# A change to a kernel

A Trainium2 kernel in raw Bass for eight cores. Each change is traced through the code before it is run; then its result is given, and at the end why.

## The inputs

From the reference program:

~~~python
D_MODEL = 2048
BATCH = 1
SEQ = 8192
DEPTH = 1
CHUNK = 128
A_HEADS = 8
A_HEAD_DIM = D_MODEL // A_HEADS
A_WIDTH = A_HEADS * A_HEAD_DIM
POOL_WINDOWS = (2, 4, 8, 16)
B_GROUPS = len(POOL_WINDOWS)
B_GROUP_DIM = D_MODEL // 8
B_WIDTH = B_GROUPS * B_GROUP_DIM
IN_COLS = 2 * A_WIDTH + B_WIDTH + 2 * D_MODEL
FFN_DIM = 5632
CONV_WIDTH = 3
N_MOD = 6
EPS = 1e-6
kernel_name = "hybrid_sgu_pool_convffn_block"
def setup_inputs(seed: int = 0) -> dict:
    key = jax.random.key(seed)
    ks = jax.random.split(key, 24)
    f32 = jnp.float32
    L, D = DEPTH, D_MODEL
    def nrm(k, shape, scale):
        return jax.random.normal(k, shape, f32) * scale
    def gain(k, shape):
        return 1.0 + 0.02 * jax.random.normal(k, shape, f32)
    return {
        "x": jax.random.normal(ks[0], (BATCH, SEQ, D), f32),
        "c": jax.random.normal(ks[1], (BATCH, D), f32),
        "w_ada": nrm(ks[2], (L, D, N_MOD * D), 0.5 * D ** -0.5),
        "b_ada": nrm(ks[3], (L, N_MOD * D), 0.01),
        "g_pre_mix": gain(ks[4], (L, D)),
        "g_post_mix": gain(ks[5], (L, D)),
        "w_in": nrm(ks[6], (L, D, IN_COLS), D ** -0.5),
        "ln_v_g": gain(ks[7], (L, A_WIDTH)),
        "ln_v_b": nrm(ks[8], (L, A_WIDTH), 0.01),
        "w_spatial": nrm(ks[9], (L, A_HEADS, CHUNK, CHUNK), CHUNK ** -0.5),
        "b_spatial": gain(ks[10], (L, A_HEADS, CHUNK)),
        "w_pool": nrm(ks[11], (L, B_GROUPS, B_GROUP_DIM, B_GROUP_DIM), B_GROUP_DIM ** -0.5),
        "pool_scale": gain(ks[12], (L, B_WIDTH)),
        "w_branch_a": nrm(ks[13], (L, A_WIDTH, D), A_WIDTH ** -0.5),
        "w_branch_b": nrm(ks[14], (L, B_WIDTH, D), B_WIDTH ** -0.5),
        "w_out": nrm(ks[15], (L, D, D), D ** -0.5),
        "g_pre_ffn": gain(ks[16], (L, D)),
        "g_post_ffn": gain(ks[17], (L, D)),
        "w_up": nrm(ks[18], (L, D, 2 * FFN_DIM), D ** -0.5),
        "conv_w": nrm(ks[19], (L, CONV_WIDTH, 2 * FFN_DIM), CONV_WIDTH ** -0.5),
        "conv_b": nrm(ks[20], (L, 2 * FFN_DIM), 0.01),
        "w_down": nrm(ks[21], (L, FFN_DIM, D), FFN_DIM ** -0.5),
    }
~~~

## The kernel

This version passes the check below. Parts that the changes do not touch are left out, as marked.

~~~python
import contextlib
import numpy as np
import concourse.bass as bass
import concourse.mybir as mybir
from concourse.bass_utils import run_bass_kernel_spmd
F32 = mybir.dt.float32
BF16 = mybir.dt.bfloat16
AF = mybir.ActivationFunctionType
ALU = mybir.AluOpType
AX = mybir.AxisListType
NCORE = 8
D = 2048
KC = 16
TOK = 1024
TM = 1152
NCH = 9
NE = 1026
FFN = 5632
NG = 4
GB = 11
EPS = 1e-6
POOL_WINDOWS = (2, 4, 8, 16)
V_GPM, V_GQM, V_GPF, V_GQF, V_PS, V_CW, V_CB = 0, 16, 32, 48, 64, 72, 72 + 264
NV = 72 + 264 + 88
UP_PCS = ((0, 512), (512, 512), (1024, 384))
def down_pcs(k):
    return ((0, 640), (640, 640), (1280, 640), (1920, 128)) if k == NG - 1 else ((0, 512), (512, 512), (1024, 512), (1536, 512))
# ... lines 28 to 38 left out
def weight_offsets():
    out = {}
    for name, blocks in weight_layout().items():
        off = 0
        for b in blocks:
            out[(name,) + b] = off
            off += 128 * b[1] * b[3]
        out[name] = off
    return out
class Plan:
    ENGS = ("pe", "act", "dve", "pool", "sp")
    def __init__(self):
        self.q = {e: [] for e in self.ENGS}
        self.cnt = {e: 0 for e in self.ENGS}
        self.waited = {e: {} for e in self.ENGS}
        self.semnames = list(self.ENGS)
    def new_sem(self, name):
        self.cnt[name] = 0
        self.semnames.append(name)
        return name
    def _waits(self, eng, deps):
        for d in deps:
            if d is None:
                continue
            s, v = d
            if v <= 0 or self.waited[eng].get(s, 0) >= v:
                continue
            self.waited[eng][s] = v
            self.q[eng].append(("w", s, v))
    def op(self, eng, fn, deps=(), signal=True):
        self._waits(eng, deps)
        if signal:
            self.cnt[eng] += 1
            self.q[eng].append(("o", fn, eng, 1))
            return (eng, self.cnt[eng])
        self.q[eng].append(("o", fn, None, 0))
        return None
    def dma(self, eng, fn, sem, deps=()):
        self._waits(eng, deps)
        self.cnt[sem] += 16
        self.q[eng].append(("o", fn, sem, 16))
        return (sem, self.cnt[sem])
    def wait(self, eng, deps):
        self._waits(eng, deps)
    def emit(self, block, sems):
        def run(engname, e):
            for it in self.q[engname]:
                if it[0] == "w":
                    e.wait_ge(sems[it[1]], it[2])
                else:
                    ins = it[1](e)
                    if it[2] is not None:
                        ins.then_inc(sems[it[2]], it[3])
# ... lines 92 to 97 left out
        if self.q["pool"]:
            block.gpsimd(lambda e: run("pool", e))
        if self.q["sp"]:
            block.sync(lambda e: run("sp", e))
DEBUG = False
def build_program():
    nc = bass.Bass("TRN2", target_bir_lowering=False)
    dbg = {}
    if DEBUG:
        for nm, n in (("dbg_h", 16 * 1152), ("dbg_vn", 9 * 2048), ("dbg_sg", 16 * 1026), ("dbg_mg", 16 * 1026), ("dbg_q", 8 * 1026)):
            dbg[nm] = nc.dram_tensor(nm, [128, n], BF16, kind="ExternalOutput").ap()
    def din(name, shape, dt=F32):
        return nc.dram_tensor(name, list(shape), dt, kind="ExternalInput").ap()
    xT = din("xT", [D, TM])
    c_col = din("c_col", [128, KC])
    b_ada_fm = din("b_ada_fm", [128, 96])
    vec_fm_d = din("vec_fm", [128, NV])
    ln_rows = din("ln_rows", [2, D])
    bs_exp_d = din("bs_exp", [1, 2048])
    wsT_d = din("wsT", [128, 8 * 128])
    tri_d = din("tri", [128, 128])
    poolA_d = din("poolA", [128, 16 * 128])
    wpool_d = din("wpool", [128, 4 * 2 * 256])
    hmask_d = din("hmask", [128, 1])
    w_off = weight_offsets()
    w_dram = {name: din(name, [w_off[name]]) for name in weight_layout()}
    w_ada, w_in, w_ba, w_bb, w_out, w_up, w_down = ("w_ada", "w_in", "w_branch_a", "w_branch_b", "w_out", "w_up", "w_down")
    outT = nc.dram_tensor("outT", [D, TOK], F32, kind="ExternalOutput").ap()
    P = Plan()
    P.new_sem("dbg")
    def dump(nm, src2d, deps):
        if DEBUG:
            P.dma("sp", lambda e: e.dma_start(out=dbg[nm][:, :], in_=src2d), "dbg", deps=deps)
    for s in ("ring0", "ring1", "ring2", "ring3", "ld", "ldp", "ld2s", "ld2h", "ldc", "xin", "st", "fin", "xp0", "xp1", "xp2"):
        P.new_sem(s)
    with contextlib.ExitStack() as es:
        def sb(name, shape, dt):
            return es.enter_context(nc.sbuf_tensor(name, list(shape), dt))
        R1 = sb("R1", [128, 34848], BF16)
        RC = sb("RC", [128, 16416], BF16)
        RD = sb("RD", [128, 18432], BF16)
        RING = sb("RING", [128, 3 * 8192], BF16)
        SC = sb("SC", [128, 4104], F32)
        ps = es.enter_context(nc.psum_tensor("ps", [128, 4096], F32))
        def bview(reg, off_b, nbytes, dt):
            a = reg[:, off_b // 2:(off_b + nbytes) // 2]
            return a if dt == BF16 else a.bitcast(F32)
        def v3(ap2, k):
            return ap2.rearrange("p (k n) -> p k n", k=k)
        gu = v3(bview(R1, 0, 32832, BF16), 16)
# ... lines 148 to 163 left out
        NACT = GB + 2
        actb = v3(bview(RD, 0, NACT * 2048, BF16), NACT)
        hT = v3(bview(RD, 0, 36864, BF16), 16)
        h2T = ya
# ... lines 168 to 170 left out
        mod_fm = sb("mod_fm", [128, 96], F32)
# ... lines 172 to 174 left out
        gs_m, ggm, gsf, ggf = (derived[:, 0:16], derived[:, 16:32], derived[:, 32:48], derived[:, 48:64])
        ccol = sb("ccol", [128, KC], F32)
        scb = sb("scb", [128, KC], BF16)
        epst = sb("epst", [128, 1], F32)
        hmask = sb("hmask_sb", [128, 1], F32)
# ... lines 180 to 186 left out
        def scv(off, n, dt=F32):
            a = SC[:, off:off + n]
            return a if dt == F32 else a.bitcast(BF16)
        sems = {n: es.enter_context(nc.semaphore(n)) for n in P.semnames}
# ... lines 191 to 193 left out
        def _load(spec, side=None, deps=()):
            w_ap, r0, nk, c0, ncols = spec
            if side is None:
                s = ring_order.pop(0)
                flat, sem, deps = ring_flat[s][:, 0:nk * ncols], "ring%d" % s, ring_free[s]
                ring_free[s] = []
            else:
                s, flat, sem = None, side_flat[side][:, 0:nk * ncols], "ring3"
            dst = flat.rearrange("p (k n) -> p k n", k=nk)
            off = w_off[(w_ap, r0, nk, c0, ncols)]
            src = w_dram[w_ap][off:off + 128 * nk * ncols].rearrange("(p n) -> p n", p=128)
            tok = P.dma("pool", lambda e: e.dma_start(out=flat, in_=src), sem, deps=deps)
            return s, dst, tok
        def load_piece(w_ap, r0, nk, c0, ncols):
            return _load((w_ap, r0, nk, c0, ncols))
        def free_slot(s, tok):
            ring_free[s] = [tok]
            ring_order.append(s)
        bank_free = [[] for _ in range(8)]
        blk_next = [0]
        tm_next = [0]
        def bank(b):
            return ps[:, b * 512:(b + 1) * 512]
        def alloc_blk():
            i = blk_next[0] % 2
            blk_next[0] += 1
            deps = bank_free[3 * i] + bank_free[3 * i + 1] + bank_free[3 * i + 2]
            return i, deps
        def blk_view(i, n):
            return ps[:, 3 * i * 512:(3 * i + 3) * 512].rearrange("p (k n) -> p k n", k=3)[:, :, 0:n]
        def set_blk_free(i, toks):
            for b in range(3):
                bank_free[3 * i + b] = list(toks)
        def alloc_tm():
            b = tm_next[0] % 6
            tm_next[0] += 1
            return b, bank_free[b]
        pe_hooks = []
        def fm_block(lhsTs, rhs_fn, pieces, deps, kdeps=None):
# ... lines 233 to 250 left out
        PCS_H = [(126, 342), (468, 342), (810, 342)]
        PCS_E = [(0, 342), (342, 342), (684, 342)]
        PCS_T = [(0, 512), (512, 512)]
        def all_ad():
            return [("act", P.cnt["act"]), ("dve", P.cnt["dve"]), ("pool", P.cnt["pool"])]
# ... lines 256 to 259 left out
        ldc_all = ("ldc", P.cnt["ldc"])
# ... lines 261 to 275 left out
        for kc in range(KC):
# ... lines 277 to 282 left out
        for kc in range(KC):
# ... lines 284 to 291 left out
            sq_free[b] = [stat_tok]
        def inv_rms(dst, src, deps):
            t_s = P.op("act", lambda e: e.activation(out=dst, in_=src, func=AF.Sqrt, bias=epst[:], scale=1.0), deps=list(deps) + [t_ms])
            return t_s, P.op("dve", lambda e: e.reciprocal(out=dst, in_=dst), deps=[t_s])
        t_s0, t_r0 = inv_rms(v3(rstd0, 3), blk_view(st_i, 384), [stat_tok])
        set_blk_free(st_i, [t_s0])
        mod_tok = [None] * 24
# ... lines 299 to 301 left out
        mod_turn = [None]
        def mod_piece(j):
            s, wt, t_w = load_piece(w_ada, 0, KC, j * 512, 512)
            tok = None
            for kc in range(KC):
                r = kc % 4
                tok = P.op("pe", lambda e, kc=kc, wt=wt, r=r: e.matmul(ps[32 * r:32 * r + 1, 3584:4096], lhsT=scb[:, kc:kc + 1], rhs=wt[:, kc, :],
                                                                       start=(kc < 4), stop=(kc >= KC - 4)),
                           deps=[t_w, t_sc, t_ones, mod_row_free[0]] if kc == 0 else (), signal=(kc == KC - 1))
            free_slot(s, tok)
            t_hi = P.op("dve", lambda e: e.tensor_copy(out=modhl[0][:], in_=ps[:, 3584:4096]), deps=[tok, mod_hl_free[0]])
            t_lo = P.op("dve", lambda e: e.tensor_tensor(out=modhl[1][:], in0=ps[:, 3584:4096], in1=modhl[0][:], op=ALU.subtract), deps=[t_hi])
            mod_row_free[0] = t_lo
            def turn():
                tok = None
                for q in range(4):
                    for i in range(2):
                        tok = P.op("pe", lambda e, q=q, i=i: e.matmul(ps[:, 3072 + q:3072 + q + 1], lhsT=modhl[i][:, q * 128:(q + 1) * 128],
                                                                      rhs=sel4[:, 0:1], start=(i == 0), stop=(i == 1)),
                                   deps=[t_lo, t_ones, mod_col_free[0]] + bank_free[6] if q + i == 0 else (), signal=(q + i == 4))
                mod_hl_free[0] = tok
                t_m = P.op("dve", lambda e, j=j: e.tensor_tensor(out=mod_fm[:, 4 * j:4 * j + 4], in0=ps[:, 3072:3076],
                                                                in1=bada[:, 4 * j:4 * j + 4], op=ALU.add), deps=[tok, ldc_all])
                mod_col_free[0] = t_m
                bank_free[6] = [t_m]
                bank_free[7] = [t_m]
                mod_tok[j] = t_m
            mod_turn[0] = turn
        def mod_finish():
            if mod_turn[0] is not None:
                t = mod_turn[0]
                mod_turn[0] = None
                t()
# ... lines 335 to 341 left out
        for kc in range(KC):
# ... lines 343 to 361 left out
        mod_queue = list(range(8, 24))
        mod_ctr = [0]
        def maybe_mod(every=2, limit=20):
            mod_ctr[0] += 1
            if mod_queue and mod_queue[0] < limit and mod_ctr[0] % every == 0:
                mod_piece(mod_queue.pop(0))
# ... lines 368 to 440 left out
        def evac_copy(i, out3, deps):
            k = evac_rr[0] % 2
            evac_rr[0] += 1
            if k == 0:
                t = P.op("act", lambda e: e.activation(out=out3, in_=blk_view(i, 342), func=AF.Copy), deps=deps)
            else:
                t = P.op("dve", lambda e: e.tensor_copy(out=out3, in_=blk_view(i, 342)), deps=deps)
            set_blk_free(i, [t])
            return t
# ... lines 450 to 571 left out
        hT_dead = st9["last_pe"]
        gates_done = all_ad()
        PN = 342
        t_ggm = P.op("dve", lambda e: e.tensor_tensor(out=ggm, in0=mod_fm[:, 32:48], in1=vec[:, V_GQM:V_GQM + 16], op=ALU.mult),
                     deps=[mod_tok[11], ldc_all])
        t_gsf = P.op("dve", lambda e: e.scalar_tensor_tensor(out=gsf, in0=mod_fm[:, 64:80], scalar=1.0, in1=vec[:, V_GPF:V_GPF + 16],
                                                             op0=ALU.add, op1=ALU.mult), deps=[mod_tok[19], ldc_all])
        def sc_bufs(off, n, count, dt):
            size = n // 2 if dt == BF16 else n
            return [SC[:, off + i * size:off + (i + 1) * size].bitcast(BF16) if dt == BF16 else SC[:, off + i * size:off + (i + 1) * size]
                    for i in range(count)]
        sqm = sc_bufs(0, PN, 4, BF16)
        sqx = sc_bufs(4 * 171, PN, 8, BF16)
        rstd_m, rstd_x = sc_bufs(12 * 171, PN, 2, F32)
        tf = sc_bufs(12 * 171 + 2 * PN, PN, 4, F32)
        sqm_free = [[] for _ in sqm]
        sqx_free = [[] for _ in sqx]
        tf_free = [[] for _ in tf]
        rstd_m_free = list(gates_done)
        rstd_x_free = list(gates_done)
        mix_buf = [part_f32[0], part_f32[2], part_f32[0]]
        x_buf = part_f32[1]
        part_free = {0: gates_done, 2: gates_done}
        x_free = gates_done
        x_tok = [None] * 3
        h2_tok = [None] * 3
        spill_tok = [None] * 3
        later = []
        def run_later(n):
            for _ in range(n):
                if later:
                    later.pop(0)()
        def load_x(t):
            for q in range(2):
                P.dma("sp", lambda e, q=q: e.dma_start(out=x_buf[:, q * 8:(q + 1) * 8, :],
                                                       in_=xT[q * 1024:(q + 1) * 1024, 126 + t * PN:126 + (t + 1) * PN].rearrange("(k p) n -> p k n", p=128)),
                      "xp%d" % t, deps=x_free)
            x_tok[t] = ("xp%d" % t, P.cnt["xp%d" % t])
        def mix_chain(t, m, t_stat):
            t_s, t_r = inv_rms(rstd_m, bank(6)[:, 0:PN], [t_stat, t_ggm] + rstd_m_free)
            bank_free[6] = [t_s]
            xm_tok = []
            state = {}
            def stat2(b, t_sq):
                def go():
                    tok = P.op("pe", lambda e: e.matmul(bank(7)[:, 0:PN], lhsT=ones_bf[:], rhs=sqx[b % 8], start=(b == 0), stop=(b == KC - 1)),
                               deps=[t_sq] + (bank_free[7] if b == 0 else []))
                    sqx_free[b % 8] = [tok]
                    state["tok"] = tok
                return go
            def chunk(b):
                t_a = P.op("dve", lambda e: e.scalar_tensor_tensor(out=m[:, b, :], in0=m[:, b, :], scalar=ggm[:, b:b + 1], in1=rstd_m,
                                                                   op0=ALU.mult, op1=ALU.mult), deps=[t_r])
                t_x = P.op("dve", lambda e: e.tensor_tensor(out=m[:, b, :], in0=m[:, b, :], in1=x_buf[:, b, :], op=ALU.add), deps=[t_a, x_tok[t]])
                xm_tok.append(t_x)
                rstd_m_free[:] = [t_a]
                t_sq = P.op("act", lambda e: e.activation(out=sqx[b % 8], in_=m[:, b, :], func=AF.Square), deps=[t_x] + sqx_free[b % 8])
                return stat2(b, t_sq)
            def spill(q):
                lo = 2 if t == 0 else 0
                return P.dma("sp", lambda e: e.dma_start(out=outT[q * 512:(q + 1) * 512, t * PN + lo - 2:(t + 1) * PN - 2].rearrange("(k p) n -> p k n", p=128),
                                                         in_=m[:, q * 4:(q + 1) * 4, lo:PN]), "st", deps=[xm_tok[-1]])
            def finish():
                t_s2, t_r2 = inv_rms(rstd_x, bank(7)[:, 0:PN], [state["tok"], t_gsf] + rstd_x_free)
                bank_free[7] = [t_s2]
                for b in range(KC):
                    f = b % 4
                    t_a = P.op("dve", lambda e, b=b, f=f: e.scalar_tensor_tensor(out=tf[f], in0=m[:, b, :], scalar=gsf[:, b:b + 1], in1=rstd_x,
                                                                                 op0=ALU.mult, op1=ALU.mult), deps=[t_r2] + tf_free[f])
                    t_h = P.op("act", lambda e, b=b, f=f: e.activation(out=h2T[:, t, b, :], in_=tf[f], func=AF.Identity,
                                                                       bias=mod_fm[:, 48 + b:49 + b], scale=1.0), deps=[t_a, mod_tok[15], part_pe[t]])
                    tf_free[f] = [t_h]
                    rstd_x_free[:] = [t_a]
                if t == 0:
                    t_h = P.op("dve", lambda e: e.tensor_scalar(out=h2T[:, 0, :, 0:2], in0=h2T[:, 0, :, 0:2], scalar1=hmask[:, 0:1], scalar2=None, op0=ALU.mult),
                               deps=[t_h, ldc_all])
                h2_tok[t] = t_h
                part_free[0 if t != 1 else 2] = [t_a, spill_tok[t]]
            def pair(b):
                def go():
                    gos = [chunk(b), chunk(b + 1)]
                    if b % 4 == 2:
                        spill_tok[t] = spill(b // 4)
                    if b == KC - 2:
                        x_free[:] = [xm_tok[-1]]
                        if t < 2:
                            load_x(t + 1)
                    pending.append(gos)
                return go
            pending = []
            def step(b):
                def go():
                    if b < KC:
                        pair(b)()
                    if len(pending) > (1 if b < KC else 0):
                        for g in pending.pop(0):
                            g()
                    if b >= KC and not pending:
                        finish()
                return go
            for b in range(0, KC + 2, 2):
                later.append(step(b))
        x_free = list(x_free)
        load_x(0)
        wo = []
        for g in range(4):
            spec = ("w_out", 0, KC, g * 512, 512)
            wo.append(load_piece(*spec) if g < 3 else _load(spec, "mix", [hT_dead]))
        part_pe = [None] * 3
        nev = [0]
        for t in range(3):
            m = mix_buf[t]
            mfree = list(part_free[0 if t != 1 else 2])
            prev = None
            for blk in range(KC):
                s, wt, t_w = wo[blk // 4]
                bl = blk % 4
                b, bdeps = alloc_tm()
                for kc in range(KC):
                    tok = P.op("pe", lambda e, b=b, kc=kc, wt=wt, bl=bl, t=t: e.matmul(bank(b)[:, 0:PN], lhsT=wt[:, kc, bl * 128:(bl + 1) * 128],
                                                                                      rhs=ya[:, t, kc, :], start=(kc == 0), stop=(kc == KC - 1)),
                               deps=[t_w, merged_ready] + bdeps if kc == 0 else (), signal=(kc == KC - 1))
                q = blk % 4
                if nev[0] % 2 == 0:
                    t_e = P.op("act", lambda e, b=b, blk=blk, m=m: e.activation(out=m[:, blk, :], in_=bank(b)[:, 0:PN], func=AF.Copy), deps=[tok] + mfree)
                else:
                    t_e = P.op("dve", lambda e, b=b, blk=blk, m=m: e.tensor_copy(out=m[:, blk, :], in_=bank(b)[:, 0:PN]), deps=[tok] + mfree)
                nev[0] += 1
                bank_free[b] = [t_e]
                t_sq = P.op("act", lambda e, blk=blk, m=m, q=q: e.activation(out=sqm[q], in_=m[:, blk, :], func=AF.Square),
                            deps=[t_e] + gates_done + sqm_free[q])
                def stat(blk=blk, q=q, t_sq=t_sq):
                    tk = P.op("pe", lambda e: e.matmul(bank(6)[:, 0:PN], lhsT=ones_bf[:], rhs=sqm[q], start=(blk == 0), stop=(blk == KC - 1)),
                              deps=[t_sq] + (bank_free[6] if blk == 0 else []))
                    sqm_free[q] = [tk]
                    return tk
                if prev is not None:
                    prev()
                prev = stat
                run_later(1)
                if t == 2 and bl == 3 and blk < 12:
                    free_slot(s, tok)
            part_pe[t] = tok
            if t < 2:
                last_stat = prev
                def start_chain(t=t, m=m, last_stat=last_stat):
                    mix_chain(t, m, last_stat())
                later.append(start_chain)
        mix_dead = tok
        last_stat = prev
        def start_chain_c():
            mix_chain(2, mix_buf[2], last_stat())
        later.append(start_chain_c)
        def ffn_up_specs(k, half):
            col_base = half * FFN + k * GB * 128
            return [("w_up", 0, KC, col_base + pc0, pn) for (pc0, pn) in UP_PCS]
        down_last = {}
        act_ready = {}
        def act_slot(k, m):
            return actb[:, (k * GB + m) % NACT, :]
        def act_deps(k, m):
            if k == 0:
                return [mix_dead]
            d = down_last.get(k - 1 if m >= 2 else k - 2)
            return [d if d is not None else mix_dead]
        def conv(half, k, m, raw, cbuf, t_raw, cb_free_toks, c0, n):
            mg = k * GB + m
            cwc = V_CW + (half * 44 + mg) * 3
            cbc = V_CB + half * 44 + mg
            dst = act_slot(k, m)[:, c0:c0 + n]
            t_c0 = P.op("act", lambda e: e.activation(out=cbuf, in_=raw[:, 2:n + 2], func=AF.Identity, bias=vec[:, cbc:cbc + 1], scale=vec[:, cwc + 2:cwc + 3]),
                        deps=[t_raw, ldc_all] + cb_free_toks)
            t_c1 = P.op("dve", lambda e: e.scalar_tensor_tensor(out=cbuf, in0=raw[:, 1:n + 1], scalar=vec[:, cwc + 1:cwc + 2], in1=cbuf,
                                                                op0=ALU.mult, op1=ALU.add), deps=[t_c0])
            t_c2 = P.op("dve", lambda e: e.scalar_tensor_tensor(out=cbuf, in0=raw[:, 0:n], scalar=vec[:, cwc:cwc + 1], in1=cbuf,
                                                                op0=ALU.mult, op1=ALU.add), deps=[t_c1])
            if half == 0:
                t_o = P.op("act", lambda e: e.activation(out=dst, in_=cbuf, func=AF.Gelu_apprx_tanh), deps=[t_c2] + act_deps(k, m))
            else:
                t_o = P.op("dve", lambda e: e.tensor_tensor(out=dst, in0=dst, in1=cbuf, op=ALU.mult), deps=[t_c2] + act_ready[(k, m)])
            return t_c2, t_o
        up0 = [load_piece(*sp_) for sp_ in ffn_up_specs(0, 0)]
        up0_blocks = [(up0[p], bl) for p in range(3) for bl in range(UP_PCS[p][1] // 128)]
        NAB = 2 * PN
        rawAB = [bview(R1, 43776 + i * 2736, 2736, F32) for i in range(2)]
        cbAB = [bview(R1, 43776 + 5472 + i * 2728, 2728, F32) for i in range(2)]
        rawC = [bview(R1, 43776 + 10928 + i * 1376, 1376, F32) for i in range(2)]
        cbC = [bview(R1, 43776 + 13680 + i * 1368, 1368, F32) for i in range(2)]
        ctail = bview(R1, 43776 + 16416, 8 * GB, F32).rearrange("p (m n) -> p m n", n=2)
        raw_free = [[], []]
        cbf = [[], []]
        tail_tok = [None] * GB
        b_done = None
        for m in range(GB):
            (s, wt, t_w), bl = up0_blocks[m]
            i, bdeps = alloc_blk()
            first = True
            if m:
                run_later(1)
            for kc in range(KC):
                for t in range(2):
                    last = kc == KC - 1 and t == 1
                    tok = P.op("pe", lambda e, i=i, t=t, kc=kc, wt=wt, bl=bl: e.matmul(bank(3 * i + t)[:, 0:PN], lhsT=wt[:, kc, bl * 128:(bl + 1) * 128],
                                                                                      rhs=h2T[:, t, kc, :], start=(kc == 0), stop=(kc == KC - 1)),
                               deps=([t_w, h2_tok[0], h2_tok[1]] + bdeps) if first else (), signal=last)
                    first = False
            run_later(1)
            b = m % 2
            t_st = P.op("act", lambda e, i=i, b=b: e.activation(out=v3(rawAB[b], 2), in_=blk_view(i, PN)[:, 0:2, :], func=AF.Copy),
                        deps=[tok] + raw_free[b] + part_free[2])
            set_blk_free(i, [t_st])
            tail_tok[m] = P.op("dve", lambda e, b=b, m=m: e.tensor_copy(out=ctail[:, m, :], in_=rawAB[b][:, NAB - 2:NAB]), deps=[t_st] + part_free[2])
            t_c2, t_o = conv(0, 0, m, rawAB[b], cbAB[b], t_st, cbf[b], 0, NAB - 2)
            raw_free[b] = [t_c2]
            cbf[b] = [t_o]
            act_ready[(0, m)] = [t_o]
        while later:
            run_later(1)
        raw_free = [[], []]
        cbf = [[], []]
        for m in range(GB):
            (s, wt, t_w), bl = up0_blocks[m]
            bk, bdeps = alloc_tm()
            for kc in range(KC):
                tok = P.op("pe", lambda e, bk=bk, kc=kc, wt=wt, bl=bl: e.matmul(bank(bk)[:, 0:PN], lhsT=wt[:, kc, bl * 128:(bl + 1) * 128],
                                                                               rhs=h2T[:, 2, kc, :], start=(kc == 0), stop=(kc == KC - 1)),
                           deps=[t_w, h2_tok[2]] + bdeps if kc == 0 else (), signal=(kc == KC - 1))
            b = m % 2
            t_hd = P.op("dve", lambda e, b=b, m=m: e.tensor_copy(out=rawC[b][:, 0:2], in_=ctail[:, m, :]), deps=[tail_tok[m]] + raw_free[b])
            t_st = P.op("act", lambda e, bk=bk, b=b: e.activation(out=rawC[b][:, 2:PN + 2], in_=bank(bk)[:, 0:PN], func=AF.Copy),
                        deps=[tok, t_hd] + raw_free[b])
            bank_free[bk] = [t_st]
            t_c2, t_o = conv(0, 0, m, rawC[b], cbC[b], t_st, cbf[b], NAB - 2, PN)
            raw_free[b] = [t_c2]
            cbf[b] = [t_o]
# ... lines 807 to 815 left out
        nblk = [0]
        def up_block(k, half, m, wt, t_w, bl):
            i, tok = fm_block([wt[:, kc, bl * 128:(bl + 1) * 128] for kc in range(KC)],
                              lambda kc, c0, n: h2T[:, c0 // PN, kc, :], PCS_E, [t_w])
            b = nblk[0] % 2
            nblk[0] += 1
            t_st = P.op("act", lambda e: e.activation(out=v3(stg[b], 3), in_=blk_view(i, PN), func=AF.Copy), deps=[tok] + stg_free[b])
            set_blk_free(i, [t_st])
            t_c2, t_o = conv(half, k, m, stg[b], cb[b], t_st, cb_free[b], 0, TOK)
            stg_free[b] = [t_c2]
            cb_free[b] = [t_o]
            act_ready[(k, m)] = [t_o]
            return tok
        y_ready = [None] * KC
        held = None
        for k in range(NG):
            for half in (0, 1):
# ... lines 833 to 835 left out
                for p, sp_ in enumerate(ffn_up_specs(k, half)):
                    if held is not None:
                        s, wt, t_w = held
                        held = None
                        bl0 = 1
                        m = 1
                    else:
                        s, wt, t_w = load_piece(*sp_)
                        bl0 = 0
                    for bl in range(bl0, sp_[4] // 128):
                        tok = up_block(k, half, m, wt, t_w, bl)
                        m += 1
                    free_slot(s, tok)
            if k < NG - 1:
                held = load_piece(*ffn_up_specs(k + 1, 0)[0])
                up_block(k + 1, 0, 0, held[1], held[2], 0)
                for q, (c0, n) in enumerate(down_pcs(k)):
                    s, wt, t_w = load_piece("w_down", k * GB, GB, c0, n)
                    for ob in range(n // 128):
                        o = c0 // 128 + ob
                        i, tok = fm_block([wt[:, kc, ob * 128:(ob + 1) * 128] for kc in range(GB)],
                                          lambda kc, c0, n, k=k: act_slot(k, kc)[:, c0:c0 + n], PCS_T, [t_w],
                                          kdeps=[act_ready[(k, kc)][-1] for kc in range(GB)])
                        src = ps[:, 3 * i * 512:(3 * i + 2) * 512]
                        if k == 0:
                            if o % 2:
                                t_y = P.op("dve", lambda e, o=o, src=src: e.tensor_copy(out=yT[:, o, :], in_=src), deps=[tok, spill_all] + first_done)
                            else:
                                t_y = P.op("act", lambda e, o=o, src=src: e.activation(out=yT[:, o, :], in_=src, func=AF.Copy), deps=[tok, spill_all] + first_done)
                        else:
                            t_y = P.op("dve", lambda e, o=o, src=src: e.tensor_tensor(out=yT[:, o, :], in0=src, in1=yT[:, o, :], op=ALU.add),
                                       deps=[tok, y_ready[o]])
                        set_blk_free(i, [t_y])
                        y_ready[o] = t_y
                    free_slot(s, tok)
                    if mod_queue and (q == 0 or (k == 0 and q == 2)):
                        mod_piece(mod_queue.pop(0))
                down_last[k] = tok
        k = NG - 1
        t_ggf = P.op("dve", lambda e: e.tensor_tensor(out=ggf, in0=mod_fm[:, 80:96], in1=vec[:, V_GQF:V_GQF + 16], op=ALU.mult),
                     deps=[mod_tok[23], ldc_all])
        wd = []
        for j, (c0, n) in enumerate(down_pcs(k)):
            spec = ("w_down", k * GB, GB, c0, n)
            wd.append(load_piece(*spec) if j < 3 else _load(spec, "down", [mix_dead]))
        up_done = all_ad()
        sqy = [SC[:, i * 256:(i + 1) * 256].bitcast(BF16) for i in range(4)]
        sqy_free = [list(up_done) for _ in range(4)]
        rstd_y = [SC[:, 1024:1536], SC[:, 1536:1792], SC[:, 1792:2048]]
        fin_q = []
        P.op("act", lambda e: e.activation(out=rstd_y[0][:, 0:1], in_=epst[:], func=AF.Sqrt), deps=up_done)
        def finish_part(j, c0, n, t_stat):
            t_s, t_r = inv_rms(rstd_y[j][:, 0:n], bank(6 + j % 2)[:, 0:n], [t_stat, t_ggf] + up_done)
            bank_free[6 + j % 2] = [t_s]
            def one(o):
                def go():
                    t_a = P.op("dve", lambda e: e.scalar_tensor_tensor(out=yT[:, o, c0:c0 + n], in0=yT[:, o, c0:c0 + n], scalar=ggf[:, o:o + 1],
                                                                       in1=rstd_y[j][:, 0:n], op0=ALU.mult, op1=ALU.mult), deps=[t_r])
                    if o % 4 == 3:
                        P.dma("pool", lambda e: e.dma_start(out=outT[(o - 3) * 128:(o + 1) * 128, c0:c0 + n].rearrange("(k p) n -> p k n", p=128),
                                                            in_=yT[:, o - 3:o + 1, c0:c0 + n], accum_op=ALU.add), "fin", deps=[t_a, spill_all])
                return go
            for o in range(KC):
                fin_q.append(one(o))
        parts = ((0, 512), (512, 256), (768, 256))
        stat_q = []
        nsq = [0]
        for j, (c0, n) in enumerate(parts):
            for o in range(KC):
                pc = min(o // 5, 3)
                s, wt, t_w = wd[pc]
                ob = o - 5 * pc
                bk, bdeps = alloc_tm()
                for kc in range(GB):
                    tok = P.op("pe", lambda e, bk=bk, kc=kc, wt=wt, ob=ob, c0=c0, n=n: e.matmul(bank(bk)[:, 0:n], lhsT=wt[:, kc, ob * 128:(ob + 1) * 128],
                                                                                                rhs=act_slot(NG - 1, kc)[:, c0:c0 + n], start=(kc == 0), stop=(kc == GB - 1)),
                               deps=([t_w] + bdeps if kc == 0 else []) + act_ready[(k, kc)], signal=(kc == GB - 1))
# ... lines 913 to 917 left out
                t_sq = P.op("act", lambda e, o=o, q=q, c0=c0, n=n: e.activation(out=sqy[q][:, 0:n], in_=yT[:, o, c0:c0 + n], func=AF.Square),
                            deps=[t_y] + sqy_free[q])
                def stat(j=j, c0=c0, n=n, o=o, q=q, t_sq=t_sq):
                    tk = P.op("pe", lambda e: e.matmul(bank(6 + j % 2)[:, 0:n], lhsT=ones_bf[:], rhs=sqy[q][:, 0:n], start=(o == 0), stop=(o == KC - 1)),
                              deps=[t_sq] + (bank_free[6 + j % 2] if o == 0 else []))
                    sqy_free[q] = [tk]
                    if o == KC - 1:
                        finish_part(j, c0, n, tk)
# ... lines 926 to 933 left out
        while fin_q:
            fin_q.pop(0)()
        P.wait("sp", [("fin", P.cnt["fin"])])
        if DEBUG:
            P.wait("sp", [("dbg", P.cnt["dbg"])])
        P.emit(block, sems)
    return nc
_NC_CACHE = {}
def _pool_mats(first_core):
    A = np.zeros((4, 4, 128, 128), np.float32)
    for gi, win in enumerate(POOL_WINDOWS):
        for t in range(128):
            for j in range(t - win + 1, t + 1):
                if j >= 0:
                    A[2, gi, j, t] += 1.0 / win
                else:
                    A[3, gi, 128 + j, t] += 1.0 / win
            A[2, gi, t, t] -= 1.0
            cnt = min(t + 1, win)
            for j in range(max(0, t - win + 1), t + 1):
                A[0, gi, j, t] += 1.0 / cnt
            A[0, gi, t, t] -= 1.0
    if not first_core:
        A[0] = A[2]
        A[1] = A[3]
    return np.ascontiguousarray(A.transpose(2, 0, 1, 3).reshape(128, 16 * 128))
def kernel(x, c, w_ada, b_ada, g_pre_mix, g_post_mix, w_in, ln_v_g, ln_v_b, w_spatial, b_spatial,
# ... lines 961 to 964 left out
    S = x.shape[1]
    assert S == NCORE * TOK
    def fm(v, nblk):
        return np.asarray(v, f).reshape(nblk, 128).T
# ... lines 969 to 977 left out
    common = {
# ... lines 979 to 984 left out
        "tri": np.ascontiguousarray(np.triu(np.ones((128, 128), f))),
        "wpool": np.ascontiguousarray(np.asarray(w_pool[0], f).reshape(4, 2, 128, 256).transpose(2, 0, 1, 3).reshape(128, 2048)),
    }
    weights = {"w_ada": w_ada, "w_in": w_in, "w_branch_a": w_branch_a, "w_branch_b": w_branch_b, "w_out": w_out, "w_up": w_up, "w_down": w_down}
    for name, blocks in weight_layout().items():
        w = np.asarray(weights[name][0], f)
        common[name] = np.concatenate([
            w[r0 * 128:(r0 + nk) * 128, c0:c0 + n].reshape(nk, 128, n).transpose(1, 0, 2).reshape(-1)
            for (r0, nk, c0, n) in blocks])
    in_maps = []
    for core in range(NCORE):
        m = dict(common)
        m["xT"] = np.ascontiguousarray(xpad[core * TOK:core * TOK + TM].T)
        m["poolA"] = _pool_mats(core == 0)
        m["hmask"] = np.full((128, 1), 0.0 if core == 0 else 1.0, f)
        in_maps.append(m)
    if "nc" not in _NC_CACHE:
        _NC_CACHE["nc"] = build_program()
    res = run_bass_kernel_spmd(_NC_CACHE["nc"], in_maps, core_ids=list(range(NCORE)))
    if DEBUG:
        _NC_CACHE["dbg"] = [{k: np.asarray(v) for k, v in r.items() if k.startswith("dbg_")} for r in res.results]
    outs = [np.asarray(r["outT"], f) for r in res.results]
    full = np.concatenate(outs, axis=1).T
    return np.ascontiguousarray(full[None], f)
~~~

## The check

Each version is built for the chip and then run in the instruction-level simulator with its race detector on. The run must end, and the outputs must be finite and agree with the reference within bounds. A version can fail by a data race, a semaphore race, a deadlock, NaN or inf, wrong values, a read of memory that it has not written, or a refusal by the build. The simulator fills memory that was never written with NaN and refuses most reads of bytes that still belong to an earlier tile. The race detector takes semaphore waits and drains, with what follows from them, as order. Queue order serves between TensorE's matmuls and transposes, except in the row-tile case below; on another engine it does not order a compute instruction's write after an earlier compute instruction's read, whatever the distance. It also counts as data races, when nothing orders them, two engines on one PSUM bank and 32-partition quadrant, reads included; two matmuls from different row tiles of one tiling mode into one bank and quadrant; and two Pool instructions in which different Q7 cores both read or both write the same 16 partitions, the cores being counted from each operand's start partition. A wait on an engine's compute instruction covers its earlier compute instructions. Most reads of SBUF or PSUM bytes last written under another tensor's name are refused, padding included.

## Change 1, to the kernel above

~~~diff
--- before.py
+++ after.py
@@ -109,6 +109,7 @@
     def din(name, shape, dt=F32):
         return nc.dram_tensor(name, list(shape), dt, kind="ExternalInput").ap()
     xT = din("xT", [D, TM])
+    xP = din("xP", [3, 128, 16 * 342])
     c_col = din("c_col", [128, KC])
     b_ada_fm = din("b_ada_fm", [128, 96])
     vec_fm_d = din("vec_fm", [128, NV])
@@ -202,7 +203,7 @@
             dst = flat.rearrange("p (k n) -> p k n", k=nk)
             off = w_off[(w_ap, r0, nk, c0, ncols)]
             src = w_dram[w_ap][off:off + 128 * nk * ncols].rearrange("(p n) -> p n", p=128)
-            tok = P.dma("pool", lambda e: e.dma_start(out=flat, in_=src), sem, deps=deps)
+            tok = P.dma("pool", lambda e: e.dma_start(out=flat, in_=src, max_dma_last_dim=4096), sem, deps=deps)
             return s, dst, tok
         def load_piece(w_ap, r0, nk, c0, ncols):
             return _load((w_ap, r0, nk, c0, ncols))
@@ -582,13 +583,18 @@
                     for i in range(count)]
         sqm = sc_bufs(0, PN, 4, BF16)
         sqx = sc_bufs(4 * 171, PN, 8, BF16)
-        rstd_m, rstd_x = sc_bufs(12 * 171, PN, 2, F32)
-        tf = sc_bufs(12 * 171 + 2 * PN, PN, 4, F32)
+        tf = sc_bufs(12 * 171, PN, 4, F32)
+        rstd_m, rstd_x = bank(4)[:, 0:PN], bank(5)[:, 0:PN]
         sqm_free = [[] for _ in sqm]
         sqx_free = [[] for _ in sqx]
         tf_free = [[] for _ in tf]
-        rstd_m_free = list(gates_done)
-        rstd_x_free = list(gates_done)
+        rstd_m_free = gates_done + bank_free[4]
+        rstd_x_free = gates_done + bank_free[5]
+        mid_next = [0]
+        def alloc_mid():
+            b = mid_next[0] % 4
+            mid_next[0] += 1
+            return b, bank_free[b]
         mix_buf = [part_f32[0], part_f32[2], part_f32[0]]
         x_buf = part_f32[1]
         part_free = {0: gates_done, 2: gates_done}
@@ -603,15 +609,20 @@
                     later.pop(0)()
         def load_x(t):
             for q in range(2):
-                P.dma("sp", lambda e, q=q: e.dma_start(out=x_buf[:, q * 8:(q + 1) * 8, :],
-                                                       in_=xT[q * 1024:(q + 1) * 1024, 126 + t * PN:126 + (t + 1) * PN].rearrange("(k p) n -> p k n", p=128)),
+                P.dma("sp", lambda e, q=q: e.dma_start(out=x_buf[:, q * 8:(q + 1) * 8, :].rearrange("p k n -> p (k n)"),
+                                                       in_=xP[t, :, q * 8 * PN:(q + 1) * 8 * PN]),
                       "xp%d" % t, deps=x_free)
             x_tok[t] = ("xp%d" % t, P.cnt["xp%d" % t])
-        def mix_chain(t, m, t_stat):
-            t_s, t_r = inv_rms(rstd_m, bank(6)[:, 0:PN], [t_stat, t_ggm] + rstd_m_free)
-            bank_free[6] = [t_s]
+        def mix_chain(t, m, get_stat):
             xm_tok = []
             state = {}
+            pending = []
+            def root():
+                state["s"] = P.op("act", lambda e: e.activation(out=rstd_m, in_=bank(6)[:, 0:PN], func=AF.Sqrt, bias=epst[:], scale=1.0),
+                                  deps=[get_stat(), t_ggm] + rstd_m_free)
+                bank_free[6] = [state["s"]]
+            def invert():
+                state["r"] = P.op("dve", lambda e: e.reciprocal(out=rstd_m, in_=rstd_m), deps=[state["s"]])
             def stat2(b, t_sq):
                 def go():
                     tok = P.op("pe", lambda e: e.matmul(bank(7)[:, 0:PN], lhsT=ones_bf[:], rhs=sqx[b % 8], start=(b == 0), stop=(b == KC - 1)),
@@ -621,56 +632,57 @@
                 return go
             def chunk(b):
                 t_a = P.op("dve", lambda e: e.scalar_tensor_tensor(out=m[:, b, :], in0=m[:, b, :], scalar=ggm[:, b:b + 1], in1=rstd_m,
-                                                                   op0=ALU.mult, op1=ALU.mult), deps=[t_r])
-                t_x = P.op("dve", lambda e: e.tensor_tensor(out=m[:, b, :], in0=m[:, b, :], in1=x_buf[:, b, :], op=ALU.add), deps=[t_a, x_tok[t]])
+                                                                   op0=ALU.mult, op1=ALU.mult), deps=[state["r"]])
+                rstd_m_free[:] = [t_a]
+                t_x = P.op("pool", lambda e: e.tensor_tensor(out=m[:, b, :], in0=m[:, b, :], in1=x_buf[:, b, :], op=ALU.add), deps=[t_a, x_tok[t]])
                 xm_tok.append(t_x)
-                rstd_m_free[:] = [t_a]
                 t_sq = P.op("act", lambda e: e.activation(out=sqx[b % 8], in_=m[:, b, :], func=AF.Square), deps=[t_x] + sqx_free[b % 8])
-                return stat2(b, t_sq)
+                pending.append(stat2(b, t_sq))
             def spill(q):
                 lo = 2 if t == 0 else 0
                 return P.dma("sp", lambda e: e.dma_start(out=outT[q * 512:(q + 1) * 512, t * PN + lo - 2:(t + 1) * PN - 2].rearrange("(k p) n -> p k n", p=128),
                                                          in_=m[:, q * 4:(q + 1) * 4, lo:PN]), "st", deps=[xm_tok[-1]])
-            def finish():
-                t_s2, t_r2 = inv_rms(rstd_x, bank(7)[:, 0:PN], [state["tok"], t_gsf] + rstd_x_free)
-                bank_free[7] = [t_s2]
-                for b in range(KC):
-                    f = b % 4
-                    t_a = P.op("dve", lambda e, b=b, f=f: e.scalar_tensor_tensor(out=tf[f], in0=m[:, b, :], scalar=gsf[:, b:b + 1], in1=rstd_x,
-                                                                                 op0=ALU.mult, op1=ALU.mult), deps=[t_r2] + tf_free[f])
-                    t_h = P.op("act", lambda e, b=b, f=f: e.activation(out=h2T[:, t, b, :], in_=tf[f], func=AF.Identity,
-                                                                       bias=mod_fm[:, 48 + b:49 + b], scale=1.0), deps=[t_a, mod_tok[15], part_pe[t]])
-                    tf_free[f] = [t_h]
-                    rstd_x_free[:] = [t_a]
-                if t == 0:
-                    t_h = P.op("dve", lambda e: e.tensor_scalar(out=h2T[:, 0, :, 0:2], in0=h2T[:, 0, :, 0:2], scalar1=hmask[:, 0:1], scalar2=None, op0=ALU.mult),
-                               deps=[t_h, ldc_all])
-                h2_tok[t] = t_h
-                part_free[0 if t != 1 else 2] = [t_a, spill_tok[t]]
             def pair(b):
                 def go():
-                    gos = [chunk(b), chunk(b + 1)]
+                    chunk(b)
+                    chunk(b + 1)
                     if b % 4 == 2:
                         spill_tok[t] = spill(b // 4)
                     if b == KC - 2:
                         x_free[:] = [xm_tok[-1]]
                         if t < 2:
                             load_x(t + 1)
-                    pending.append(gos)
+                    while len(pending) > 4:
+                        pending.pop(0)()
                 return go
-            pending = []
-            def step(b):
+            def drain():
+                for g in pending[:2]:
+                    g()
+                del pending[:2]
+            def root2():
+                state["s2"] = P.op("act", lambda e: e.activation(out=rstd_x, in_=bank(7)[:, 0:PN], func=AF.Sqrt, bias=epst[:], scale=1.0),
+                                   deps=[state["tok"], t_gsf] + rstd_x_free)
+                bank_free[7] = [state["s2"]]
+            def invert2():
+                state["r2"] = P.op("dve", lambda e: e.reciprocal(out=rstd_x, in_=rstd_x), deps=[state["s2"]])
+            def norm(b0):
                 def go():
-                    if b < KC:
-                        pair(b)()
-                    if len(pending) > (1 if b < KC else 0):
-                        for g in pending.pop(0):
-                            g()
-                    if b >= KC and not pending:
-                        finish()
+                    for b in range(b0, b0 + 4):
+                        f = b % 4
+                        t_a = P.op("dve", lambda e, b=b, f=f: e.scalar_tensor_tensor(out=tf[f], in0=m[:, b, :], scalar=gsf[:, b:b + 1], in1=rstd_x,
+                                                                                     op0=ALU.mult, op1=ALU.mult), deps=[state["r2"]] + tf_free[f])
+                        t_h = P.op("act", lambda e, b=b, f=f: e.activation(out=h2T[:, t, b, :], in_=tf[f], func=AF.Identity,
+                                                                           bias=mod_fm[:, 48 + b:49 + b], scale=1.0), deps=[t_a, mod_tok[15], part_pe[t]])
+                        tf_free[f] = [t_h]
+                        rstd_x_free[:] = [t_a]
+                    if b0 == KC - 4:
+                        if t == 0:
+                            t_h = P.op("dve", lambda e: e.tensor_scalar(out=h2T[:, 0, :, 0:2], in0=h2T[:, 0, :, 0:2], scalar1=hmask[:, 0:1], scalar2=None, op0=ALU.mult),
+                                       deps=[t_h, ldc_all])
+                        h2_tok[t] = t_h
+                        part_free[0 if t != 1 else 2] = [t_a, spill_tok[t]]
                 return go
-            for b in range(0, KC + 2, 2):
-                later.append(step(b))
+            later.extend([root, invert] + [pair(b) for b in range(0, KC, 2)] + [drain, lambda: (drain(), root2()), invert2] + [norm(b) for b in range(0, KC, 4)])
         x_free = list(x_free)
         load_x(0)
         wo = []
@@ -686,7 +698,7 @@
             for blk in range(KC):
                 s, wt, t_w = wo[blk // 4]
                 bl = blk % 4
-                b, bdeps = alloc_tm()
+                b, bdeps = alloc_mid()
                 for kc in range(KC):
                     tok = P.op("pe", lambda e, b=b, kc=kc, wt=wt, bl=bl, t=t: e.matmul(bank(b)[:, 0:PN], lhsT=wt[:, kc, bl * 128:(bl + 1) * 128],
                                                                                       rhs=ya[:, t, kc, :], start=(kc == 0), stop=(kc == KC - 1)),
@@ -708,20 +720,14 @@
                 if prev is not None:
                     prev()
                 prev = stat
-                run_later(1)
+                run_later(2 if blk == KC - 1 else 1)
                 if t == 2 and bl == 3 and blk < 12:
                     free_slot(s, tok)
             part_pe[t] = tok
             if t < 2:
-                last_stat = prev
-                def start_chain(t=t, m=m, last_stat=last_stat):
-                    mix_chain(t, m, last_stat())
-                later.append(start_chain)
+                mix_chain(t, m, prev)
         mix_dead = tok
-        last_stat = prev
-        def start_chain_c():
-            mix_chain(2, mix_buf[2], last_stat())
-        later.append(start_chain_c)
+        mix_chain(2, mix_buf[2], prev)
         def ffn_up_specs(k, half):
             col_base = half * FFN + k * GB * 128
             return [("w_up", 0, KC, col_base + pc0, pn) for (pc0, pn) in UP_PCS]
@@ -764,22 +770,24 @@
         b_done = None
         for m in range(GB):
             (s, wt, t_w), bl = up0_blocks[m]
-            i, bdeps = alloc_blk()
+            b0 = 2 * (m % 2)
+            bdeps = bank_free[b0] + bank_free[b0 + 1]
             first = True
             if m:
                 run_later(1)
             for kc in range(KC):
                 for t in range(2):
                     last = kc == KC - 1 and t == 1
-                    tok = P.op("pe", lambda e, i=i, t=t, kc=kc, wt=wt, bl=bl: e.matmul(bank(3 * i + t)[:, 0:PN], lhsT=wt[:, kc, bl * 128:(bl + 1) * 128],
+                    tok = P.op("pe", lambda e, b0=b0, t=t, kc=kc, wt=wt, bl=bl: e.matmul(bank(b0 + t)[:, 0:PN], lhsT=wt[:, kc, bl * 128:(bl + 1) * 128],
                                                                                       rhs=h2T[:, t, kc, :], start=(kc == 0), stop=(kc == KC - 1)),
                                deps=([t_w, h2_tok[0], h2_tok[1]] + bdeps) if first else (), signal=last)
                     first = False
             run_later(1)
             b = m % 2
-            t_st = P.op("act", lambda e, i=i, b=b: e.activation(out=v3(rawAB[b], 2), in_=blk_view(i, PN)[:, 0:2, :], func=AF.Copy),
+            t_st = P.op("act", lambda e, b0=b0, b=b: e.activation(out=v3(rawAB[b], 2), in_=v3(ps[:, b0 * 512:(b0 + 2) * 512], 2)[:, :, 0:PN], func=AF.Copy),
                         deps=[tok] + raw_free[b] + part_free[2])
-            set_blk_free(i, [t_st])
+            bank_free[b0] = [t_st]
+            bank_free[b0 + 1] = [t_st]
             tail_tok[m] = P.op("dve", lambda e, b=b, m=m: e.tensor_copy(out=ctail[:, m, :], in_=rawAB[b][:, NAB - 2:NAB]), deps=[t_st] + part_free[2])
             t_c2, t_o = conv(0, 0, m, rawAB[b], cbAB[b], t_st, cbf[b], 0, NAB - 2)
             raw_free[b] = [t_c2]
@@ -787,11 +795,12 @@
             act_ready[(0, m)] = [t_o]
         while later:
             run_later(1)
+        bank_free[4], bank_free[5] = list(rstd_m_free), list(rstd_x_free)
         raw_free = [[], []]
         cbf = [[], []]
         for m in range(GB):
             (s, wt, t_w), bl = up0_blocks[m]
-            bk, bdeps = alloc_tm()
+            bk, bdeps = alloc_mid()
             for kc in range(KC):
                 tok = P.op("pe", lambda e, bk=bk, kc=kc, wt=wt, bl=bl: e.matmul(bank(bk)[:, 0:PN], lhsT=wt[:, kc, bl * 128:(bl + 1) * 128],
                                                                                rhs=h2T[:, 2, kc, :], start=(kc == 0), stop=(kc == KC - 1)),
@@ -846,6 +855,8 @@
                         tok = up_block(k, half, m, wt, t_w, bl)
                         m += 1
                     free_slot(s, tok)
+                    if mod_queue and p == 0:
+                        mod_piece(mod_queue.pop(0))
             if k < NG - 1:
                 held = load_piece(*ffn_up_specs(k + 1, 0)[0])
                 up_block(k + 1, 0, 0, held[1], held[2], 0)
@@ -868,8 +879,6 @@
                         set_blk_free(i, [t_y])
                         y_ready[o] = t_y
                     free_slot(s, tok)
-                    if mod_queue and (q == 0 or (k == 0 and q == 2)):
-                        mod_piece(mod_queue.pop(0))
                 down_last[k] = tok
         k = NG - 1
         t_ggf = P.op("dve", lambda e: e.tensor_tensor(out=ggf, in0=mod_fm[:, 80:96], in1=vec[:, V_GQF:V_GQF + 16], op=ALU.mult),
@@ -885,16 +894,22 @@
         fin_q = []
         P.op("act", lambda e: e.activation(out=rstd_y[0][:, 0:1], in_=epst[:], func=AF.Sqrt), deps=up_done)
         def finish_part(j, c0, n, t_stat):
-            t_s, t_r = inv_rms(rstd_y[j][:, 0:n], bank(6 + j % 2)[:, 0:n], [t_stat, t_ggf] + up_done)
+            t_s = P.op("act", lambda e: e.activation(out=rstd_y[j][:, 0:n], in_=bank(6 + j % 2)[:, 0:n], func=AF.Sqrt, bias=epst[:], scale=1.0),
+                       deps=[t_stat, t_ggf] + up_done)
             bank_free[6 + j % 2] = [t_s]
+            t_r = []
+            def invert():
+                t_r.append(P.op("dve", lambda e: e.reciprocal(out=rstd_y[j][:, 0:n], in_=rstd_y[j][:, 0:n]), deps=[t_s]))
             def one(o):
                 def go():
                     t_a = P.op("dve", lambda e: e.scalar_tensor_tensor(out=yT[:, o, c0:c0 + n], in0=yT[:, o, c0:c0 + n], scalar=ggf[:, o:o + 1],
-                                                                       in1=rstd_y[j][:, 0:n], op0=ALU.mult, op1=ALU.mult), deps=[t_r])
+                                                                       in1=rstd_y[j][:, 0:n], op0=ALU.mult, op1=ALU.mult), deps=t_r)
                     if o % 4 == 3:
                         P.dma("pool", lambda e: e.dma_start(out=outT[(o - 3) * 128:(o + 1) * 128, c0:c0 + n].rearrange("(k p) n -> p k n", p=128),
                                                             in_=yT[:, o - 3:o + 1, c0:c0 + n], accum_op=ALU.add), "fin", deps=[t_a, spill_all])
                 return go
+            fin_q.append(lambda: None)
+            fin_q.append(invert)
             for o in range(KC):
                 fin_q.append(one(o))
         parts = ((0, 512), (512, 256), (768, 256))
@@ -995,6 +1010,7 @@
     for core in range(NCORE):
         m = dict(common)
         m["xT"] = np.ascontiguousarray(xpad[core * TOK:core * TOK + TM].T)
+        m["xP"] = np.ascontiguousarray(m["xT"][:, 126:].reshape(16, 128, 3, 342).transpose(2, 1, 0, 3).reshape(3, 128, 16 * 342))
         m["poolA"] = _pool_mats(core == 0)
         m["hmask"] = np.full((128, 1), 0.0 if core == 0 else 1.0, f)
         in_maps.append(m)
~~~

### Trace

1. Hunks in the diff's order.
   - `xP` is a new DRAM input of shape [3, 128, 5472].
   - Weight DMAs gain `max_dma_last_dim=4096`.
   - `tf` moves to SC offset 2052. `rstd_m` and `rstd_x` move to PSUM banks 4 and 5, and `alloc_mid` cycles banks 0-3.
   - `load_x` reads `xP`.
   - `mix_chain` becomes a list of small items: root, invert, pairs, drains, root2, invert2, norms. Its residual add goes to Pool.
   - The w_out loop uses `alloc_mid` and runs two later items at blk 15.
   - The first up loop uses bank pairs 0/1 and 2/3. Banks 4 and 5 are returned afterwards.
   - `mod_piece` moves from the down pieces to up piece p == 0.
   - `finish_part` defers its reciprocal through `fin_q`.
   - The host builds `xP`.

2. `xP` contents. The host takes `xT[:, 126:]`, which has 1152-126 = 1026 = 3*342 columns, and reshapes it to (k, p, t, n). Transpose (2,1,0,3) gives (t, p, k, n). For t=1, q=1 the DMA takes columns 2736..5471, which are k = 8..15. The destination is `x_buf[:, 8:16, :]`, contiguous per partition. Element (p,k,n) is `xT[k*128+p, 126+342+n]`, the same value as before. Both sides are F32 and the sizes agree.

3. `max_dma_last_dim=4096`. A full slot has 16*512 = 8192 elements per partition, and a 640-column down piece has 11*640 = 7040. Source and destination patterns are unchanged. How the builder splits is not printed, and the Trainium skill does not say. The semaphore total expected remains 16 per call. Nothing printed turns this into a fault.

4. Are the PSUM operands legal? `root` is an ACT read of bank 6 and an F32 write to bank 4. The reciprocal has one PSUM input. The chunk op has `in0=m` in SBUF, `in1=rstd_m` in PSUM and a scalar in SBUF, so one PSUM tensor input. The Trainium skill's PSUM page allows VectorE one PSUM tensor input, and writes of 4-byte dtypes, so these hold. Pool's add touches `m` and `x_buf`, both views of SBUF, with no PSUM operand.

5. Are banks 4 and 5 shared with anyone? First use waits `gates_done + bank_free[4]` (or `[5]`), the readers of the last PE data. The w_out loop uses banks 0-3, and the first up loop uses b0 = 0 or 2, so banks 0..3. The second up loop uses `alloc_mid`. Statistics use 6 and 7. The next root waits `rstd_m_free`, the last chunk's `t_a` on DVE. Before `fm_block` may use 4 or 5 again, `bank_free[4], bank_free[5] = list(rstd_m_free), list(rstd_x_free)` supplies the last DVE reads. `blk_next` now skips eleven increments, which only changes parity. No collision arises.

6. Pacing of `later`. One chain has 2 + 8 + 3 + 4 = 17 items. One t has 15*1 + 2 = 17 calls.
   - t=0: the list is empty throughout, then chain 0 is appended.
   - t=1, blk 0: `prev` is None, so root runs `get_stat()` (stat of blk 15) and then reads bank 6. At blk 1, `prev()` starts the new group with `bank_free[6] = [state["s"]]`. Items 16 and 17 run at blk 15.
   - t=2: `mfree = list(part_free[0])` now holds chain 0's last `t_a` and `spill_tok[0]`. Chain 1 drains the same way, so `h2_tok[1]` and `part_free[2]` exist before the up loop.
   - Up loop: 1 + 2*10 = 21 calls cover chain 2's 17. Root runs at m=0 and the norms finish inside the loop.

7. Does Pool's add break the order on `m`? Chunk b writes `m` on DVE after `state["r"]`, which follows root, the stat of blk 15 and the last `t_sq`. That covers all evacuations and squares. Pool waits `[t_a, x_tok[t]]`. ACT's square waits `t_x`. Spill q=0 is made at b=2 with `xm_tok[-1]` of chunk 3, and a wait on a Pool compute instruction covers its earlier compute instructions. The norm reads `m` on DVE after r2, s2, stat2(15), t_sq(15) and t_x(15). The reload of `x_buf` waits the last Pool add. All Pool operands start at the same partition, so each Q7 core keeps its own 16.

8. `sqx` reuse and the statistic. After pair 0 pending is 2, after pair 2 it is 4, after pair 4 it falls from 6 to 4 and emits stats 0 and 1. Pair 6 emits 2 and 3. Pair 8 writes `sqx[0]` and `sqx[1]` waiting on those tokens. Pair 14 leaves 12..15, the two drains emit them, and root2 reads bank 7 after `state["tok"]` of b=15. The group starts at b=0 with `bank_free[7]`. It is complete.

9. Could Pool's queue deadlock, with weight DMAs waiting for ring slots ahead of adds? The `up0` loads wait for PE at t=2, blk 3, 7 and 11. Chain 0 and 1 adds lie before these loads. Chain 2 adds lie behind them, and those PE instructions do not need chain 2. More generally, each token comes from an operation appended earlier, so every queue agrees with one global order. No cycle exists.

10. The `st` semaphore. For t=2, ACT's blk 0 evacuation waits 64, and DVE's blk 1 evacuation waits 64 before chain 1's invert. Chain 1's first spill needs both root and invert, so no fifth spill can fill the count early.

11. Moved SC bytes. `tf` spans 2052..3420 of 4104. Its first write follows r2, whose root2 waited `rstd_x_free` with `gates_done`, and a late PE token. Later `tf` reuse waits `tf_free`. The dropped `t_ms` wait was already covered on ACT before the first `inv_rms`, whose Sqrt used `epst`.

12. First up loop. m=0 uses banks 0/1, m=1 banks 2/3, m=10 banks 0/1. PE waits both lists; ACT reads exactly columns 0:342 of both, and both lists receive `t_st`. `rawAB` lies in part 2's bytes and waits `part_free[2]`, whose norm token covers chain 1's Pool adds.

13. `mod_piece` movement. Four pieces, 20..23, are left after `limit=20`, and at least k=1 and k=2 give two calls each before k=3. `free_slot(s, tok)` precedes the call, so a slot exists. Its bank 7 matmuls do not wait `bank_free[7]`: can they meet root2's ACT read? PE has waited `h2_tok[2]`, an ACT token after root2. That covers the read. Bank 6 waits `bank_free[6]`. The turn's caller lies in left-out lines (`fm_block` is partly unseen), but up blocks use `fm_block` as down blocks do, and more follow the last piece.

14. `finish_part`. The queue gets an empty item, invert, then sixteen scalings. `deps=t_r` is read when the item runs, after invert appended its token. `bank_free[6 + j % 2]` is set at once to the Sqrt token, so j=2 waits correctly. `rstd_y[j]` is separate per j, and the final `while fin_q` empties the list.

15. Weighing. No certain or possible fault was found. The riskiest new access is the pair of rstd rows in banks 4 and 5 under the running matmuls. It is closed by `b = mid_next[0] % 4`, `b0 = 2 * (m % 2)` and the return line for banks 4 and 5. The remaining doubt is the unseen handling of the DMA keyword and the left-out lines. The forecast is that the version passes.

Verdict before the run: it passes the check (chance of passing: 85 in 100).

### Result

The version passed the check. It also gave the right result on a Trainium2 chip.

## Why change 1 passed

A near version failed with a data race:

~~~text
RaceCondition: Single-core race (core 0)
WRITE(R1) without proper synchronization with prior op READ(R1) that updates st to 16, but this WRITE only waited on st >= 0. The prior op is SDMA packets on HWDGE queue of SP (qSPDynamicHW) engines 0,1,2,3,4,5,6,7,8,9,10,11,12,13,14,15 (#28 on engine 0).
Prior Instruction I-16027 :  SP DMACopy out=[dt.float32@outT_set:[[1024, 128], [131072, 4], [1, 340]]] in=[dt.float32@R1_set+2:[[17424, 128], [342, 4], [1, 340]]] queue=qSPDynamicHW mode=Copy oob_is_err=True cce_op=AluOpType.bypass single_packet=False ant_dge_precooked=True  update:S[st]+=16
[cut]
~~~

From that version to this one:

~~~diff
--- before.py
+++ after.py
@@ -683,5 +683,5 @@
                         part_free[0 if t != 1 else 2] = [t_a, spill_tok[t]]
                 return go
-            later.extend([root, invert] + [pair(b) for b in range(0, KC, 2)] + [drain, drain, root2, invert2] + [norm(b) for b in range(0, KC, 4)])
+            later.extend([root, invert] + [pair(b) for b in range(0, KC, 2)] + [drain, lambda: (drain(), root2()), invert2] + [norm(b) for b in range(0, KC, 4)])
         x_free = list(x_free)
         load_x(0)
@@ -721,5 +721,5 @@
                     prev()
                 prev = stat
-                run_later(1)
+                run_later(2 if blk == KC - 1 else 1)
                 if t == 2 and bl == 3 and blk < 12:
                     free_slot(s, tok)
~~~

The tightest place is the reuse of `part_f32[0]`. `mix_buf` gives it to both t=0 and t=2, and at the top of t=2 `mfree = list(part_free[0 if t != 1 else 2])` takes a snapshot. The snapshot is useful only if chain 0's `norm(12)` has already run, since that item sets `part_free[0]` to `[t_a, spill_tok[t]]`.

This version has 2 + 8 + 3 + 4 = 17 items. `run_later(2 if blk == KC - 1 else 1)` makes 15 + 2 = 17 calls during t=1, so it fits with no slack. The t=2 evacuations then wait for the last DVE read and for `st` at 64.

The near version had `drain, drain, root2, invert2`, 18 items, and only 16 calls. `norm(8)` and `norm(12)` were still queued when the snapshot was taken, so `mfree` was still `gates_done`, with no `st` wait. The message matches: the prior read is a spill of four chunks of 340 columns from `R1_set+2` that raises `st` to 16. That is t=0's first spill, with `lo = 2`. The R1 write "only waited on st >= 0". The writer is not named; it is likely t=2's first evacuation, on ACT.

The rule is in the message and the check: a compute write needs a semaphore wait, or what follows from one, that covers an earlier SP-queue DMA read of the same bytes. The snapshot's timing comes from the code.

The trace in hindsight. The forecast was right. Step 6 decided it: 17 items against 15 + 2 calls, and `part_free[0]` filled before t=2 reads it. Step 10 adds the wait for 64, four spills of 16. 

Step 15 ranks the banks 4 and 5 rows as riskiest, while the near run shows the zero-slack pacing of step 6 was the closer edge. The result settles the doubts on the keyword in step 3 and on the unseen `fm_block` and turn caller in step 13, for this build and run. Step 12 places `rawAB` in part 2's bytes although the lines defining `part_f32` are left out. Step 13's "Four pieces" left over also rests on left-out `maybe_mod` calls.

To carry over. When a change splits deferred work into a different number of queue items, count items against run calls up to the point where a free list is copied, and check that the item which sets that list has already run.
